# Placement of the w_out block-sum preparation inside the per-head token loop of the GLA phase

A Trainium2 kernel in Tile, reviewed for correctness before it was run.

## The reference

~~~python
import jax, jax.numpy as jnp
from jax import lax
import numpy as np
D_MODEL = 1024
BATCH = 1
SEQ = 1024
DEPTH = 1
D_MIX = 2 * D_MODEL
D_A = D_MIX // 2
D_B = D_MIX - D_A
A_GROUPS = 8
A_GROUP_DIM = D_A // A_GROUPS
A_CHUNK = 128
B_HEADS = 4
B_DK = D_B // 2 // B_HEADS
B_DV = D_B // B_HEADS
B_GATE_RANK = 16
B_GATE_TAU = 16.0
B_CHUNK = 64
D_IN = 3 * D_A + 2 * B_HEADS * B_DK + 2 * D_B + B_GATE_RANK
EPS = 1e-6
kernel_name = "hybrid_gmlp_gla_parallel_heads"
def rmsnorm(x, g):
    xf = x.astype(jnp.float32)
    y = xf * lax.rsqrt(jnp.mean(xf * xf, axis=-1, keepdims=True) + EPS)
    return (y * g.astype(jnp.float32)).astype(x.dtype)
def layernorm(x, g, b):
    xf = x.astype(jnp.float32)
    mu = jnp.mean(xf, axis=-1, keepdims=True)
    xc = xf - mu
    y = xc * lax.rsqrt(jnp.mean(xc * xc, axis=-1, keepdims=True) + EPS)
    return (y * g.astype(jnp.float32) + b.astype(jnp.float32)).astype(x.dtype)
def chunked_sgu(u, v, ln_g, ln_b, w_s, b_s):
    bsz, s = u.shape[:2]
    n = s // A_CHUNK
    vn = layernorm(v, ln_g, ln_b).reshape(bsz, n, A_CHUNK, A_GROUPS, A_GROUP_DIM)
    causal = jnp.tril(jnp.ones((A_CHUNK, A_CHUNK), dtype=bool))
    w = jnp.where(causal[None], w_s, jnp.zeros_like(w_s))
    sp = jnp.einsum('gts,bnsgc->bntgc', w, vn) + b_s.T[None, None, :, :, None]
    return u * sp.reshape(bsz, s, D_A).astype(u.dtype)
def gla_chunked(q, k, v, log_a):
    bsz, s = q.shape[:2]
    n = s // B_CHUNK
    f32 = jnp.float32
    def blk(t, d):
        return t.astype(f32).reshape(bsz, n, B_CHUNK, B_HEADS, d).transpose(0, 3, 1, 2, 4)
    q = blk(q, B_DK) * (B_DK ** -0.5)
    k = blk(k, B_DK)
    v = blk(v, B_DV)
    b = jnp.cumsum(blk(log_a, B_DK), axis=3)
    b_last = b[:, :, :, -1:, :]
    b_ref = b[:, :, :, B_CHUNK // 2 - 1:B_CHUNK // 2, :]
    qe = q * jnp.exp(b - b_ref)
    ke = k * jnp.exp(b_ref - b)
    scores = jnp.einsum('bhncd,bhnsd->bhncs', qe, ke)
    causal = jnp.tril(jnp.ones((B_CHUNK, B_CHUNK), dtype=bool))
    scores = jnp.where(causal, scores, 0.0)
    o_intra = jnp.einsum('bhncs,bhnsv->bhncv', scores, v)
    chunk_kv = jnp.einsum('bhncd,bhncv->bhndv', k * jnp.exp(b_last - b), v)
    decay = jnp.exp(b_last[:, :, :, 0, :])
    def step(state, inp):
        dec, kv = inp
        return dec[..., None] * state + kv, state
    s0 = jnp.zeros((bsz, B_HEADS, B_DK, B_DV), f32)
    _, s_prev = lax.scan(step, s0, (decay.transpose(2, 0, 1, 3), chunk_kv.transpose(2, 0, 1, 3, 4)))
    s_prev = s_prev.transpose(1, 2, 0, 3, 4)
    o_inter = jnp.einsum('bhncd,bhndv->bhncv', q * jnp.exp(b), s_prev)
    o = o_intra + o_inter
    return o.transpose(0, 2, 3, 1, 4).reshape(bsz, s, B_HEADS, B_DV)
def hybrid_layer(x, pre_g, w_in, w_a2, b_a2, a_ln_g, a_ln_b, a_w_s, a_b_s, b_norm_g, w_out, post_g):
    bsz, s, _ = x.shape
    h = rmsnorm(x, pre_g)
    z = jnp.einsum('bsd,de->bse', h, w_in)
    sizes = [D_A, D_A, D_A, B_HEADS * B_DK, B_HEADS * B_DK, D_B, D_B, B_GATE_RANK]
    cuts = np.cumsum(sizes)[:-1].tolist()
    a_u, a_v, a_gate, b_q, b_k, b_v, b_gate, b_lr = jnp.split(z, cuts, axis=-1)
    a_out = chunked_sgu(jax.nn.gelu(a_u, approximate=False), jax.nn.gelu(a_v, approximate=False),
                        a_ln_g, a_ln_b, a_w_s, a_b_s)
    a_out = a_out * jax.nn.silu(a_gate)
    gate_logit = jnp.einsum('bsr,re->bse', b_lr.astype(jnp.float32), w_a2.astype(jnp.float32)) + b_a2.astype(jnp.float32)
    log_a = jax.nn.log_sigmoid(gate_logit) / B_GATE_TAU
    o = gla_chunked(b_q.reshape(bsz, s, B_HEADS, B_DK), b_k.reshape(bsz, s, B_HEADS, B_DK),
                    b_v.reshape(bsz, s, B_HEADS, B_DV), log_a.reshape(bsz, s, B_HEADS, B_DK))
    o = rmsnorm(o, b_norm_g.reshape(B_HEADS, B_DV)).reshape(bsz, s, D_B).astype(x.dtype)
    b_out = o * jax.nn.silu(b_gate)
    mixed = jnp.concatenate([a_out, b_out], axis=-1)
    y = jnp.einsum('bse,ed->bsd', mixed, w_out)
    return x + rmsnorm(y, post_g)
def setup_inputs(seed: int = 0) -> dict:
    key = jax.random.key(seed)
    ks = jax.random.split(key, 13)
    f32 = jnp.float32
    nrm = lambda k, shp, sc: jax.random.normal(k, shp, f32) * sc
    return {
        "x": jax.random.normal(ks[0], (BATCH, SEQ, D_MODEL), f32),
        "pre_norm_g": 1.0 + nrm(ks[1], (DEPTH, D_MODEL), 0.02),
        "w_in": nrm(ks[2], (DEPTH, D_MODEL, D_IN), D_MODEL ** -0.5),
        "w_a2": nrm(ks[3], (DEPTH, B_GATE_RANK, B_HEADS * B_DK), B_GATE_RANK ** -0.5),
        "b_a2": nrm(ks[4], (DEPTH, B_HEADS * B_DK), 0.1),
        "a_ln_g": 1.0 + nrm(ks[5], (DEPTH, D_A), 0.02),
        "a_ln_b": nrm(ks[6], (DEPTH, D_A), 0.02),
        "a_w_s": nrm(ks[7], (DEPTH, A_GROUPS, A_CHUNK, A_CHUNK), A_CHUNK ** -0.5),
        "a_b_s": 1.0 + nrm(ks[8], (DEPTH, A_GROUPS, A_CHUNK), 0.02),
        "b_norm_g": 1.0 + nrm(ks[9], (DEPTH, D_B), 0.02),
        "w_out": nrm(ks[10], (DEPTH, D_MIX, D_MODEL), D_MIX ** -0.5),
        "post_norm_g": 1.0 + nrm(ks[11], (DEPTH, D_MODEL), 0.02),
    }
def reference(x, pre_norm_g, w_in, w_a2, b_a2, a_ln_g, a_ln_b, a_w_s, a_b_s, b_norm_g, w_out, post_norm_g):
    for l in range(DEPTH):
        x = hybrid_layer(x, pre_norm_g[l], w_in[l], w_a2[l], b_a2[l], a_ln_g[l], a_ln_b[l],
                         a_w_s[l], a_b_s[l], b_norm_g[l], w_out[l], post_norm_g[l])
    return x
_first_inputs = setup_inputs
def setup_inputs(seed=0):
    import zlib
    import numpy as np
    out = dict(_first_inputs(seed))
    spreads = {}
    factors = {}
    for name, (base, spread) in spreads.items():
        noise = np.random.default_rng([zlib.crc32(name.encode()), seed]).standard_normal(out[name].shape)
        drawn = base * np.exp(spread * noise) if base else spread * noise
        out[name] = __import__('jax').numpy.asarray(drawn.astype(out[name].dtype))
    for name, factor in factors.items():
        out[name] = (out[name] * factor).astype(out[name].dtype)
    return out
_narrow_inputs = setup_inputs
def setup_inputs(seed=0):
    out = dict(_narrow_inputs(seed))
    wider = {'a_ln_g': 12.0, 'a_ln_b': 12.0, 'a_b_s': 9.49, 'b_norm_g': 5.78, 'post_norm_g': 4.5}
    for name, times in wider.items():
        mean = out[name].mean()
        out[name] = (mean + times * (out[name] - mean)).astype(out[name].dtype)
    return out
_drawn_inputs = setup_inputs
def setup_inputs(seed=0):
    import zlib
    import numpy as np
    out = dict(_drawn_inputs(seed))
    spreads = {}
    factors = {}
    for name, (base, spread) in spreads.items():
        noise = np.random.default_rng([zlib.crc32(name.encode()), seed]).standard_normal(out[name].shape)
        drawn = base * np.exp(spread * noise) if base else spread * noise
        out[name] = __import__('jax').numpy.asarray(drawn.astype(out[name].dtype))
    for name, factor in factors.items():
        out[name] = (out[name] * factor).astype(out[name].dtype)
    return out
~~~

## The kernel before

This version passed the check below.

~~~python
from contextlib import ExitStack
import concourse.bass as bass
import concourse.tile as tile
from concourse import mybir
from concourse.masks import make_identity
from concourse._compat import with_exitstack
F32 = mybir.dt.float32
F32R = mybir.dt.float32r
U8 = mybir.dt.uint8
AF = mybir.ActivationFunctionType
ALU = mybir.AluOpType
PSUM = bass.MemoryType.PSUM
P = 128
S = 1024
D = 1024
NT = S // P
KT = D // P
H = 4
DK = 128
DV = 256
G = 8
CH = 64
TAU = 16.0
EPS = 1e-6
C_U, C_V, C_G = 0, 1024, 2048
C_Q, C_K, C_BV, C_BG, C_LR = 3072, 3584, 4096, 5120, 6144
RANK = 16
@with_exitstack
def hybrid_layer(
    ctx: ExitStack,
    tc: tile.TileContext,
    x: bass.AP,
    pre_g: bass.AP,
    w_in: bass.AP,
    w_a2: bass.AP,
    b_a2: bass.AP,
    ln_g: bass.AP,
    ln_b: bass.AP,
    w_s: bass.AP,
    b_s: bass.AP,
    bn_g: bass.AP,
    w_out: bass.AP,
    post_g: bass.AP,
    out: bass.AP,
):
    nc = tc.nc
    x, out = x[0], out[0]
    pre_g, w_in, w_a2, b_a2 = pre_g[0], w_in[0], w_a2[0], b_a2[0]
    ln_g, ln_b, w_s, b_s = ln_g[0], ln_b[0], w_s[0], b_s[0]
    bn_g, w_out, post_g = bn_g[0], w_out[0], post_g[0]
    def row_bc(v, n):
        return v.rearrange("(o n) -> o n", o=1).to_broadcast([P, n])
    const = ctx.enter_context(tc.tile_pool(name="const", bufs=1))
    wts = ctx.enter_context(tc.tile_pool(name="wts", bufs=1))
    dram = ctx.enter_context(tc.tile_pool(name="dram", bufs=1, space=bass.MemoryType.DRAM))
    hps = ctx.enter_context(ExitStack())
    hp = hps.enter_context(tc.tile_pool(name="hp", bufs=1, side="right", reuse_waits="tile"))
    mixs = ctx.enter_context(ExitStack())
    mixp = mixs.enter_context(tc.tile_pool(name="mixp", bufs=1))
    psum = ctx.enter_context(tc.tile_pool(name="psum", bufs=8, space=PSUM))
    def bank():
        return psum.tile([P, 512], F32, tag="ps", name="ps")
    pending = []
    def later(fn, n=1):
        pending.append([n, fn])
    def tick():
        due = []
        for p in list(pending):
            p[0] -= 1
            if p[0] <= 0:
                pending.remove(p)
                due.append(p[1])
        for fn in due:
            fn()
    ident = const.tile([P, P], F32, name="ident")
    make_identity(nc, ident)
    LINE = 32
    neghalf = const.tile([P, LINE], F32, name="neghalf")
    nc.vector.memset(neghalf, -0.5)
    def rsqrt(dst, mean, more=None):
        if more is None:
            nc.gpsimd.tensor_scalar(out=dst, in0=mean, scalar1=EPS, scalar2=None, op0=ALU.add)
        else:
            nc.gpsimd.tensor_scalar(
                out=dst, in0=mean, scalar1=EPS, scalar2=more, op0=ALU.add, op1=ALU.add
            )
        nc.gpsimd.tensor_tensor(out=dst, in0=dst, in1=neghalf[:, : dst.shape[-1]], op=ALU.pow)
    def split(hi, lo, src, eng=None):
        nc.scalar.copy(out=hi, in_=src)
        (eng or nc.vector).tensor_tensor(out=lo, in0=src, in1=hi.bitcast(F32), op=ALU.subtract)
    def mm3(ps, a, b, start, stop, goes_on=False):
        how = {"skip_group_check": True} if goes_on else {}
        nc.tensor.matmul(ps, a[0], b[0], start=start, stop=False, **how)
        nc.tensor.matmul(ps, a[0], b[1], start=False, stop=False, **how)
        nc.tensor.matmul(ps, a[1], b[0], start=False, stop=stop, **how)
    W = 512
    def granule(shape):
        g = wts.tile([P, 2] + shape, F32R, tag="gr", name="gr", bufs=4)
        return g[:, 0], g[:, 1]
    def raw_tile(shape):
        return wts.tile([P] + shape, F32, tag="raw", name="raw", bufs=3)
    def block_a(cols, before=lambda k2: None, fine=False, early=0):
        got = []
        for k2 in range(KT // 2):
            before(k2)
            raw = raw_tile([2, W])
            c = 0
            for c0, n in cols:
                (nc.scalar if k2 < early else nc.sync).dma_start(
                    raw[:, :, c : c + n],
                    w_in[k2 * 256 : (k2 + 1) * 256, c0 : c0 + n].rearrange("(k p) c -> p k c", p=P),
                )
                c += n
            hi, lo = granule([2, W])
            if fine:
                for j in range(2):
                    split(hi[:, j], lo[:, j], raw[:, j])
            else:
                split(hi, lo, raw)
            got += [(hi[:, j], lo[:, j]) for j in range(2)]
        return got
    def block_b(cols):
        got = []
        for k4 in range(KT // 4):
            raw = raw_tile([4, 256])
            for i, c0 in enumerate(cols):
                nc.sync.dma_start(
                    raw[:, :, i * P : (i + 1) * P],
                    w_in[k4 * 512 : (k4 + 1) * 512, c0 : c0 + P].rearrange("(k p) c -> p k c", p=P),
                )
            hi, lo = granule([4, 256])
            split(hi, lo, raw)
            got += [(hi[:, j], lo[:, j]) for j in range(4)]
        return got
    hTh, hTl = (
        [hp.tile([P, 4, S], F32R, tag="q", name="hT", bufs=4) for _ in range(2)] for _ in range(2)
    )
    hp.tile([P, 56], F32, name="pad")
    def hT(k, cols):
        return hTh[k // 4][:, k % 4, cols], hTl[k // 4][:, k % 4, cols]
    def proj_tok(ts, blk):
        ps = [bank() for _ in ts]
        for k, w in enumerate(blk):
            for p, t in zip(ps, ts):
                mm3(p, hT(k, slice(t * P, (t + 1) * P)), w, k == 0, k == KT - 1)
            if k % 4 == 3:
                tick()
        return ps
    def proj_col(hf, blk, i):
        ps = bank()
        for k, (wh, wl) in enumerate(blk):
            c = slice(i * P, (i + 1) * P)
            mm3(ps, (wh[:, c], wl[:, c]), hT(k, slice(hf * 512, (hf + 1) * 512)), k == 0, k == KT - 1)
            if k % 4 == 3:
                tick()
        return ps
    def slot_b(shape, dt=F32):
        return mixp.tile(shape, dt, tag="mixB", name="mixB", bufs=3)
    v0, sg0 = slot_b([P, NT, DV]), slot_b([P, NT, DV])
    lr_raw = const.tile([P, KT, RANK], F32, name="lr_raw")
    def evac_gate(sg, src, bg):
        nc.scalar.activation(out=sg, in_=src, func=AF.Silu)
        nc.gpsimd.tensor_tensor(out=sg, in0=sg, in1=bg, op=ALU.mult)
    def first_block(ts):
        for t, p in zip(ts, proj_tok(ts, blk)):
            nc.scalar.copy(out=v0[:, t], in_=p[:, 0:DV])
            evac_gate(sg0[:, t], p[:, DV:], bg0)
    with tc.tile_pool(name="pre", bufs=2) as pre:
        xts = {}
        def load(t, n=1):
            xts[t] = pre.tile([P, D], F32, tag="xt", name="xt", bufs=3)
            for i in range(n):
                c = slice(i * D // n, (i + 1) * D // n)
                nc.sync.dma_start(xts[t][:, c], x[t * P : (t + 1) * P, c])
        def prep(t):
            xt = xts.pop(t)
            h = pre.tile([P, D], F32, tag="h", name="h", bufs=2)
            ss = pre.tile([P, LINE], F32, tag="ss", name="ss", bufs=3)
            halves = [slice(j * W, (j + 1) * W) for j in range(2)]
            if t == 0:
                for j, c in enumerate(halves):
                    nc.scalar.activation(
                        out=h[:, c], in_=xt[:, c], func=AF.Square, scale=D ** -0.5, accum_out=ss[:, j : j + 1]
                    )
            else:
                nc.scalar.activation(out=h, in_=xt, func=AF.Square, scale=D ** -0.5, accum_out=ss[:, 0:1])
            rstd = ss[:, 0:1]
            rsqrt(rstd, rstd, ss[:, 1:2] if t == 0 else None)
            for j, c in enumerate(halves):
                nc.vector.scalar_tensor_tensor(
                    out=h[:, c], in0=xt[:, c], scalar=rstd, in1=gain[:, c], op0=ALU.mult, op1=ALU.mult
                )
                pt = bank()
                for k in range(4):
                    kk = 4 * j + k
                    nc.tensor.transpose(pt[:, k * P : (k + 1) * P], h[:, kk * P : (kk + 1) * P], ident)
                ts = slice(t * P, (t + 1) * P)
                split(hTh[j][:, :, ts], hTl[j][:, :, ts], pt.rearrange("p (k c) -> p k c", k=4))
        load(0, 2)
        gain = pre.tile([P, D], F32, name="gain", bufs=1)
        nc.sync.dma_start(gain, row_bc(pre_g, D))
        prep(0)
        blk = block_a(
            ((C_BV, DV), (C_BG, DV)), lambda k2: load(1) if k2 == 2 else None, fine=True, early=2
        )
        load(2)
        bg0 = const.tile([P, DV], F32, tag="bg", name="bg0")
        nc.gpsimd.dma_start(bg0, row_bc(bn_g[0:DV], DV))
        nc.sync.dma_start(
            lr_raw, w_in[:, C_LR : C_LR + RANK].rearrange("(k p) c -> p k c", p=P)
        )
        for t in range(NT - 2):
            first_block((t,))
            if t + 3 < NT:
                load(t + 3)
            if t == 0:
                prep(1)
            prep(t + 2)
    mix_d = dram.tile([2 * H, P, S], F32, name="mix_d")
    wo_d = dram.tile([8, 4, P, 2 * W], F32, name="wo_d")
    def wout_sums(j, half):
        b = mixp.tile([P, 4, 256], F32, tag="wb", name="wb")
        hi = mixp.tile([P, 4, 256], F32R, tag="wh", name="wh")
        for i, (row, col) in enumerate(((8, 0), (8, 1), (0, 0), (0, 1))):
            c = col * W + half * 256
            nc.sync.dma_start(b[:, i], w_out[(row + j) * P : (row + j + 1) * P, c : c + 256])
        def sums():
            sub = lambda out, a, c: nc.vector.tensor_tensor(out=out, in0=a, in1=c, op=ALU.subtract)
            sub(b[:, 0], b[:, 1], b[:, 0])
            sub(b[:, 1], b[:, 3], b[:, 1])
            sub(b[:, 3], b[:, 3], b[:, 0])
            sub(b[:, 2], b[:, 2], b[:, 3])
            split(hi, b.bitcast(F32R), b)
            for part, c in ((hi.bitcast(F32), half * 256), (b, W + half * 256)):
                nc.gpsimd.dma_start(wo_d[j, :, :, c : c + 256].rearrange("i p c -> p i c"), part)
        return sums
    with tc.tile_pool(name="gla", bufs=1) as gp:
        causal = gp.tile([P, P], F32, tag="ks", name="causal")
        nc.gpsimd.memset(causal, 1.0)
        nc.gpsimd.affine_select(
            out=causal, in_=causal, pattern=[[1, P]], base=0, channel_multiplier=-1,
            compare_op=ALU.is_ge, fill=0.0,
        )
        causal_m = gp.tile([P, 4, P], U8, name="causal_m")
        for j in range(4):
            nc.vector.tensor_copy(causal_m[:, j], causal)
        seg = gp.tile([P, 512], F32, name="seg")
        nc.vector.memset(seg, 1.0)
        nc.vector.memset(seg.rearrange("p (n c) -> p n c", c=CH)[:, :, 0:1], 0.0)
        w2_raw = gp.tile([P, 512], F32, tag="ks", name="w2_raw")
        nc.gpsimd.memset(w2_raw, 0.0)
        for i in range(4):
            nc.gpsimd.dma_start(w2_raw[32 * i : 32 * i + RANK], w_a2)
        w2 = gp.tile([P, H * DK], F32R, name="w2")
        nc.scalar.copy(out=w2, in_=w2_raw)
        nc.vector.tensor_tensor(
            out=w2[32:64], in0=w2_raw[32:64], in1=w2[32:64].bitcast(F32), op=ALU.subtract
        )
        ba = gp.tile([P, LINE], F32, name="ba")[:, 0:H]
        nc.gpsimd.dma_start(ba, b_a2.rearrange("(h p) -> p h", p=P))
        scm = gp.tile([P, 4, P], F32, name="scm")
        nc.gpsimd.memset(scm, 0.0)
        w_lr = [gp.tile([P, 4, P], F32R, tag="sc" + i, name="w_lr", bufs=2) for i in "hl"]
        for r, w in enumerate(w_lr):
            nc.gpsimd.memset(w.bitcast(F32), 0.0)
            src = lr_raw[:, 4 * r : 4 * r + 4]
            for i in (0, 1, 3):
                nc.scalar.copy(out=w[:, :, 32 * i : 32 * i + RANK], in_=src)
            nc.gpsimd.tensor_tensor(
                out=w[:, :, 64 : 64 + RANK], in0=src, in1=w[:, :, 0:RANK].bitcast(F32), op=ALU.subtract
            )
        lrT = gp.tile([P, S], F32R, name="lrT")
        for hf in range(2):
            first_block((NT - 2 + hf,))
            pl = bank()
            c = slice(hf * 512, (hf + 1) * 512)
            for k in range(KT):
                for i, part in enumerate(hT(k, c)):
                    nc.tensor.matmul(
                        pl, w_lr[k // 4][:, k % 4], part,
                        start=(k == 0 and i == 0), stop=(k == KT - 1 and i == 1),
                    )
            nc.scalar.copy(out=lrT[:, c], in_=pl)
            nc.vector.tensor_tensor(
                out=lrT[96:128, c], in0=pl[96:128], in1=lrT[96:128, c].bitcast(F32), op=ALU.subtract
            )
        tt = nc.vector.tensor_tensor
        stt = nc.vector.scalar_tensor_tensor
        sc_q = DK ** -0.5
        def gates(hd, hf):
            pz = bank()
            nc.tensor.matmul(
                pz, w2[:, hd * DK : (hd + 1) * DK], lrT[:, hf * 512 : (hf + 1) * 512],
                start=True, stop=True,
            )
            bias = ba[:, hd : hd + 1]
            f = gp.tile([P, 8, CH], F32, tag="f", name="f")
            sp = f.rearrange("p n c -> p (n c)")
            nc.scalar.activation(out=sp, in_=pz, func=AF.Abs, bias=bias)
            m = gp.tile([P, 8, CH], F32, tag="m", name="m")
            mf = m.rearrange("p n c -> p (n c)")
            nc.vector.tensor_scalar(
                out=mf, in0=pz, scalar1=bias, scalar2=0.0, op0=ALU.add, op1=ALU.min
            )
            nc.scalar.activation(out=sp, in_=sp, func=AF.Exp, scale=-1.0)
            nc.scalar.activation(out=sp, in_=sp, func=AF.Ln, bias=1.0)
            tt(out=mf, in0=mf, in1=sp, op=ALU.subtract)
            b = gp.tile([P, 8, CH], F32, tag="b", name="b")
            nc.vector.tensor_tensor_scan(
                out=b.rearrange("p n c -> p (n c)"), data0=seg, data1=mf, initial=0.0,
                op0=ALU.mult, op1=ALU.add,
            )
            d = gp.tile([P, 8, CH], F32, tag="d", name="d")
            tt(
                out=d, in0=b, in1=b[:, :, CH // 2 - 1 : CH // 2].to_broadcast([P, 8, CH]),
                op=ALU.subtract,
            )
            nc.gpsimd.tensor_tensor(
                out=f, in0=b[:, :, CH - 1 : CH].to_broadcast([P, 8, CH]), in1=b, op=ALU.subtract
            )
            ke = gp.tile([P, 8, CH], F32, tag="ke", name="ke")
            nc.scalar.activation(out=ke, in_=d, func=AF.Exp, scale=-1.0 / TAU)
            nc.scalar.activation(out=d, in_=d, func=AF.Exp, scale=1.0 / TAU)
            nc.scalar.activation(out=b, in_=b, func=AF.Exp, scale=1.0 / TAU)
            nc.scalar.activation(out=f, in_=f, func=AF.Exp, scale=1.0 / TAU)
            dec = gp.tile([P, LINE, 1], F32, tag="dec", name="dec", bufs=2)[:, 0:8]
            nc.vector.tensor_copy(dec, b[:, :, CH - 1 : CH])
            dec2 = gp.tile([P, LINE, 1], F32, tag="dec2", name="dec2", bufs=3)[:, 0:4]
            tt(out=dec2, in0=dec[:, 0::2], in1=dec[:, 1::2], op=ALU.mult)
            return b, d, f, ke, dec, dec2, m
        def parts(tag, shape, bufs):
            return [gp.tile(shape, F32R, tag=tag + i, name=tag + i, bufs=bufs) for i in "hl"]
        def qk(hd, got):
            blk = block_b((C_Q + hd * DK, C_K + hd * DK))
            for hf in range(2):
                b, d, f, ke, dec, dec2, m = gates(hd, hf)
                pk = proj_col(hf, blk, 1).rearrange("p (n c) -> p n c", c=CH)
                ks = gp.tile([P, 8, CH], F32, tag="ks", name="ks")
                tt(out=ke, in0=pk, in1=ke, op=ALU.mult)
                tt(out=ks[:, 1::2], in0=pk[:, 1::2], in1=f[:, 1::2], op=ALU.mult)
                tt(out=f[:, 0::2], in0=pk[:, 0::2], in1=f[:, 0::2], op=ALU.mult)
                tt(out=ks[:, 0::2], in0=f[:, 0::2], in1=dec[:, 1::2].to_broadcast([P, 4, CH]), op=ALU.mult)
                qs = m
                pq = proj_col(hf, blk, 0).rearrange("p (n c) -> p n c", c=CH)
                stt(out=d, in0=pq, scalar=sc_q, in1=d, op0=ALU.mult, op1=ALU.mult)
                stt(out=qs[:, 0::2], in0=pq[:, 0::2], scalar=sc_q, in1=b[:, 0::2], op0=ALU.mult, op1=ALU.mult)
                stt(out=b[:, 1::2], in0=pq[:, 1::2], scalar=sc_q, in1=b[:, 1::2], op0=ALU.mult, op1=ALU.mult)
                tt(out=qs[:, 1::2], in0=b[:, 1::2], in1=dec[:, 0::2].to_broadcast([P, 4, CH]), op=ALU.mult)
                qsp = parts("qs", [P, 4, P], 2)
                split(*[p.rearrange("p j c -> p (j c)") for p in qsp], qs.rearrange("p n c -> p (n c)"), nc.gpsimd)
                kst, sc = parts("kst", [P, 4, DK], 2), parts("sc", [P, 4, P], 2)
                def products(b=b, d=d, f=f, ke=ke, ks=ks, kst=kst, sc=sc):
                    pc = bank().rearrange("p (j c) -> p j c", j=4)
                    for j in range(4):
                        c0, c1 = 2 * j, 2 * j + 1
                        nc.tensor.matmul(pc[0:64, j, 0:64], ke[:, c0], d[:, c0], start=True, stop=True)
                        nc.tensor.matmul(pc[64:128, j, 64:128], ke[:, c1], d[:, c1], start=True, stop=True)
                        nc.tensor.matmul(pc[0:64, j, 64:128], f[:, c0], b[:, c1], start=True, stop=True)
                    nc.vector.copy_predicated(scm[0:64], causal_m[0:64], pc[0:64])
                    nc.vector.copy_predicated(
                        scm[64:128, :, 64:128], causal_m[64:128, :, 64:128], pc[64:128, :, 64:128]
                    )
                    split(*sc, scm, nc.gpsimd)
                    pt = bank()
                    for j in range(4):
                        nc.tensor.transpose(
                            pt[:, j * P : (j + 1) * P],
                            ks[:, 2 * j : 2 * j + 2].rearrange("p n c -> p (n c)"), ident,
                        )
                    split(*kst, pt.rearrange("p (j c) -> p j c", j=4))
                later(products, 2 if hf == 0 else 3)
                got.append((qsp, kst, sc, dec2))
        def attend(hd, t, got, v, sg, cur):
            qsp, kst, sc, dec2 = got[t // 4]
            j = t % 4
            po = bank()
            o = po[:, 0:DV]
            prev = cur.get("parts")
            if t < NT - 1:
                pn = bank()[:, 0:DV]
                mm3(pn, [k[:, j] for k in kst], v, True, True)
                if t == 0:
                    cur["st"] = gp.tile([P, DV], F32, tag="st", name="st")
                    nc.vector.tensor_copy(cur["st"], pn)
                else:
                    stt(
                        out=cur["st"], in0=cur["st"], scalar=dec2[:, j], in1=pn,
                        op0=ALU.mult, op1=ALU.add,
                    )
                cur["parts"] = parts("st", [P, DV], 2)
                split(*cur["parts"], cur["st"])
            mm3(o, [s[:, j] for s in sc], v, True, t == 0)
            if t > 0:
                mm3(o, [q[:, j] for q in qsp], prev, False, True)
            e = t % 2
            if e == 0:
                cur["og"] = gp.tile([P, 2, DV], F32, tag="og", name="og", bufs=2)
                cur["oss"] = gp.tile([P, LINE], F32, tag="oss", name="oss", bufs=2)[:, 0:2]
            og, oss = cur["og"], cur["oss"]
            nc.scalar.activation(
                out=og[:, e], in_=o, func=AF.Square, scale=DV ** -0.5, accum_out=oss[:, e : e + 1]
            )
            tt(out=og[:, e], in0=o, in1=sg, op=ALU.mult)
            if e == 1:
                rsqrt(oss, oss)
                for i in range(2):
                    nc.vector.tensor_scalar_mul(og[:, i], og[:, i], oss[:, i : i + 1])
                def out(t=t, og=og, mx=cur["mx"], hd=hd):
                    pt = bank()
                    ptv = pt.rearrange("p (e t c) -> p e t c", t=2, e=2)
                    for i in range(2):
                        for k in range(2):
                            nc.tensor.transpose(ptv[:, k, i], og[:, i, k * P : (k + 1) * P], ident)
                    nc.scalar.copy(
                        out=mx[:, :, (t - 1) * P : (t + 1) * P],
                        in_=pt.rearrange("p (e n) -> p e n", e=2),
                    )
                    if t % 4 == 3:
                        c = slice((t - 3) * P, (t + 1) * P)
                        nc.gpsimd.dma_start(
                            mix_d[2 * hd : 2 * hd + 2, :, c].rearrange("e p c -> p e c"), mx[:, :, c]
                        )
                later(out, 4 if t == NT - 1 else 3)
        def new_mix():
            return {"mx": slot_b([P, 2, S])}
        got = []
        qk(0, got)
        cur = new_mix()
        def first(t, got=got, cur=cur):
            v = parts("v", [P, DV], 2)
            split(*v, v0[:, t], nc.gpsimd)
            attend(0, t, got, v, sg0[:, t], cur)
        for t in range(NT):
            later(lambda t=t: first(t), 1 + t)
        units = [(j, half) for j in range(8) for half in range(2)]
        sums = None
        for hd in range(1, H):
            bg = const.tile([P, DV], F32, tag="bg", name="bg")
            nc.gpsimd.dma_start(bg, row_bc(bn_g[hd * DV : (hd + 1) * DV], DV))
            got = []
            qk(hd, got)
            cur = new_mix()
            blk = block_a(((C_BV + hd * DV, DV), (C_BG + hd * DV, DV)))
            for t in range(NT):
                (pv,) = proj_tok((t,), blk)
                v = parts("v", [P, DV], 2)
                split(*v, pv[:, 0:DV])
                sg = gp.tile([P, DV], F32, tag="sg", name="sg", bufs=2)
                evac_gate(sg, pv[:, DV:], bg)
                later(lambda t=t, got=got, v=v, sg=sg, cur=cur, hd=hd: attend(hd, t, got, v, sg, cur))
                if sums:
                    sums()
                sums = wout_sums(*units.pop(0)) if t < 6 and units else None
        blk = block_a(((C_V, 512),))
        pv_first = []
        for t in range(2):
            pv_first += proj_tok((t,), blk)
    mixs.close()
    vnp = ctx.enter_context(tc.tile_pool(name="vnp", bufs=1))
    vn = [vnp.tile([P, NT, 256], F32, name=f"vn{j}") for j in range(4)]
    def mixed_a(g, hf):
        return vn[g // 2][:, 4 * hf : 4 * hf + 4, (g % 2) * P : (g % 2 + 1) * P]
    with tc.tile_pool(name="sgu", bufs=1) as sp_:
        ht = {
            i: [sp_.tile([P, 4, W], F32R, name=f"ht{i}{p}") for p in "hl"] for i in ("1", "2", "-4")
        }
        for i, kh, hf in (("b11", 0, 0), ("b12", 0, 1), ("3", 0, 1), ("b21", 1, 0), ("b22", 1, 1)):
            ht[i] = [p[kh][:, :, hf * W : (hf + 1) * W] for p in (hTh, hTl)]
        def wide():
            return sp_.tile([P, W], F32, tag="u", name="u", bufs=4)
        vtt = nc.vector.tensor_tensor
        def whole(name, k):
            x = wide()
            vtt(out=x, in0=ht[name][0][:, k].bitcast(F32), in1=ht[name][1][:, k].bitcast(F32), op=ALU.add)
            return x
        def minus(a, b, out):
            vtt(out=out, in0=a, in1=b, op=ALU.subtract)
        def sums_h(k):
            part = lambda i: [p[:, k] for p in ht[i]]
            b11, b12 = whole("b11", k), whole("b12", k)
            minus(b12, b11, b12)
            split(*part("1"), b12)
            b22 = whole("b22", k)
            minus(b22, b12, b22)
            split(*part("2"), b22)
            b21 = whole("b21", k)
            minus(b21, b22, b21)
            split(*part("-4"), b21)
        def third_sum_h(k):
            b22, b12 = whole("b22", k), whole("b12", k)
            minus(b22, b12, b22)
            split(*[p[:, k] for p in ht["3"]], b22)
        sums_at = ((0, 5), (0, 7), (1, 1), (1, 3))
        wsr = wts.tile([P, G, P], F32, tag="raw", name="wsr", bufs=3)
        nc.gpsimd.dma_start(wsr, w_s.rearrange("g t s -> t g s"))
        nc.gpsimd.affine_select(
            out=wsr, in_=wsr, pattern=[[0, G], [-1, P]], base=0, channel_multiplier=1,
            compare_op=ALU.is_ge, fill=0.0,
        )
        q = sp_.tile([P, G, P], F32, name="q")
        nc.gpsimd.dma_start(
            q.rearrange("p g t -> p (g t)"), row_bc(b_s.rearrange("g t -> (g t)"), G * P)
        )
        gb = sp_.tile([P, 4, G], F32, name="gb")
        nc.gpsimd.dma_start(gb[:, 0], ln_g.rearrange("(g p) -> p g", p=P))
        nc.gpsimd.dma_start(gb[:, 1], ln_b.rearrange("(g p) -> p g", p=P))
        stats = sp_.tile([P, NT, 4, 6], F32, name="stats")
        wsT = sp_.tile([P, G, P], F32, name="wsT")
        for i in range(2):
            if i == 1:
                blk = block_a(((C_V + 512, 512),))
            for n, t in enumerate(range(NT) if i == 0 else (4, 5, 6, 7, 0, 1, 2, 3)):
                pv = pv_first[t] if i == 0 and t < 2 else proj_tok((t,), blk)[0]
                for j in range(2):
                    vt = vn[2 * i + j][:, t]
                    nc.scalar.activation(out=vt, in_=pv[:, j * 256 : (j + 1) * 256], func=AF.Gelu)
                    nc.vector.bn_stats(out=stats[:, t, 2 * i + j], in_=vt)
                if (i, n) == (0, 4):
                    for r in range(2):
                        pt = bank()
                        for g in range(4):
                            nc.tensor.transpose(pt[:, g * P : (g + 1) * P], wsr[:, 4 * r + g], ident)
                        nc.scalar.copy(
                            out=wsT[:, 4 * r : 4 * r + 4], in_=pt.rearrange("p (g c) -> p g c", g=4)
                        )
                if (i, n) in sums_at:
                    sums_h(sums_at.index((i, n)))
                if i == 1 and n >= 4:
                    third_sum_h(n - 4)
                if (i, n) == (1, 2):
                    ones = wide()[:, 0:P]
                    nc.vector.memset(ones, 1.0)
                    for r in range(2):
                        pt = bank()
                        nc.tensor.matmul(
                            pt, ones, wsT[:, 4 * r : 4 * r + 4].rearrange("p g t -> p (g t)"),
                            start=True, stop=True,
                        )
                        for g in range(4 * r, 4 * r + 4):
                            nc.vector.scalar_tensor_tensor(
                                out=q[:, g], in0=pt[:, (g % 4) * P : (g % 4 + 1) * P],
                                scalar=gb[:, 1, g : g + 1], in1=q[:, g], op0=ALU.mult, op1=ALU.add,
                            )
        mv = sp_.tile([P, NT, 4], F32, name="mv")[:, :, 0:2]
        for t in range(NT):
            nc.vector.bn_aggr(out=mv[:, t], in_=stats[:, t].rearrange("p a b -> p (a b)"))
        rs = sp_.tile([P, LINE, 1], F32, name="rs")[:, 0:NT]
        rsqrt(rs.rearrange("p t o -> p (t o)"), mv[:, :, 1])
        def norm(j):
            for t in range(NT):
                nc.vector.tensor_scalar(
                    out=vn[j][:, t], in0=vn[j][:, t], scalar1=mv[:, t, 0:1], scalar2=rs[:, t],
                    op0=ALU.subtract, op1=ALU.mult,
                )
        def gating(g):
            for hf in range(2):
                pt = bank().rearrange("p (c t) -> p c t", c=4)
                part = mixed_a(g, hf)
                for c in range(4):
                    nc.tensor.matmul(pt[:, c], part[:, c], wsT[:, g], start=True, stop=True)
                nc.vector.scalar_tensor_tensor(
                    out=part, in0=pt, scalar=gb[:, 0, g : g + 1],
                    in1=q[:, g : g + 1].to_broadcast([P, 4, P]), op0=ALU.mult, op1=ALU.add,
                )
                for u in waiting.pop((g, hf), []):
                    nc.vector.tensor_tensor(out=part, in0=part, in1=u, op=ALU.mult)
            ready.add(g)
        def block_s(g):
            cols = (C_U + g * P, C_G + g * P)
            raws = []
            for kh in range(2):
                raw = raw_tile([4, 2, P])
                for i, c0 in enumerate(cols):
                    nc.sync.dma_start(
                        raw[:, :, i], w_in[kh * 512 : (kh + 1) * 512, c0 : c0 + P].rearrange("(k p) c -> p k c", p=P)
                    )
                raws.append(raw)
            (a11, a21), (a12, a22) = [[r[:, :, i] for i in range(2)] for r in raws]
            got = {}
            def pair(*names):
                hi, lo = granule([2, 4, P])
                for i, n in enumerate(names):
                    got[n] = (hi[:, i], lo[:, i])
                return hi, lo
            hi, lo = pair("a11", "a12")
            split(hi[:, 0], lo[:, 0], a11)
            split(hi[:, 1], lo[:, 1], a12)
            s = raw_tile([2, 4, P])
            vtt(out=s[:, 1], in0=a21, in1=a22, op=ALU.add)
            minus(s[:, 1], a11, s[:, 0])
            split(*pair("s2", "s1"), s)
            minus(a12, s[:, 0], a12)
            minus(a11, a21, a11)
            hi, lo = pair("s3", "s4")
            split(hi[:, 0], lo[:, 0], a11)
            split(hi[:, 1], lo[:, 1], a12)
            hi, lo = pair("a22", "")
            split(hi[:, 0], lo[:, 0], a22)
            return got
        def product_h(ps, a, b, first):
            for k in range(4):
                mm3(ps, [p[:, k] for p in a], [p[:, k] for p in b], first and k == 0, k == 3, not first)
            tick()
        waiting, ready = {}, set()
        norm(0)
        for g in range(G):
            a = block_s(g)
            bx, bz, bw = bank(), bank(), bank()
            done = {}
            def give(hf, u, g=g):
                if g in ready:
                    part = mixed_a(g, hf)
                    vtt(out=part, in0=part, in1=u.rearrange("p (c t) -> p c t", c=4), op=ALU.mult)
                else:
                    waiting.setdefault((g, hf), []).append(u.rearrange("p (c t) -> p c t", c=4))
            product_h(bx, a["a11"], ht["b11"], True)
            c11 = wide()
            nc.scalar.copy(out=c11, in_=bx)
            product_h(bz, a["a12"], ht["b21"], True)
            vtt(out=c11, in0=bz, in1=c11, op=ALU.add)
            if g >= 1:
                gating(g)
            product_h(bx, a["s2"], ht["2"], False)
            c12 = wide()
            nc.scalar.copy(out=c12, in_=bx)
            product_h(bw, a["s1"], ht["1"], True)
            c22 = wide()
            nc.scalar.copy(out=c22, in_=bw)
            product_h(bx, a["s3"], ht["3"], False)
            vtt(out=c22, in0=bx, in1=c22, op=ALU.add)
            if g == 0:
                gating(0)
            product_h(bw, a["s4"], ht["b22"], False)
            vtt(out=c12, in0=bw, in1=c12, op=ALU.add)
            for hf, c in enumerate((c11, c12)):
                nc.scalar.activation(out=c, in_=c, func=AF.Gelu)
                give(hf, c)
            if g in (0, 1, 2):
                norm(g + 1)
            product_h(bx, a["a22"], ht["-4"], False)
            nc.scalar.activation(out=c22, in_=c22, func=AF.Silu)
            give(1, c22)
            c21 = wide()
            nc.scalar.activation(out=c21, in_=bx, func=AF.Silu)
            give(0, c21)
        first_raw = raw_tile([2, W])
        nc.sync.dma_start(first_raw, mix_d[0:2, :, 0:512].rearrange("j p c -> p j c"))
        first_a = granule([2, 4, P])
        split(*[p.rearrange("p j t c -> p j (t c)") for p in first_a], first_raw)
    hps.close()
    with tc.tile_pool(name="outp", bufs=1, side="right", reuse_waits="tile") as op:
        vtt = nc.vector.tensor_tensor
        small = op.tile([P, 4 * LINE], F32, name="small")
        pog = op.tile([P, D], F32, name="pog")
        nc.gpsimd.dma_start(pog, row_bc(post_g, D))
        a12, a22 = ([mixed_a(j, hf) for j in range(8)] for hf in range(2))
        a11 = []
        a21 = []
        def from_mix(j, hf):
            a = op.tile([P, 4, P], F32, name=f"a{hf}{j}")
            nc.sync.dma_start(
                a.rearrange("p t c -> p (t c)"), mix_d[j, :, hf * 512 : (hf + 1) * 512]
            )
            return a
        def left(j, what):
            if what == "a11":
                a11.append(from_mix(j, 0))
                return a11[j]
            if what == "s1":
                a21.append(from_mix(j, 1))
                vtt(out=a21[j], in0=a21[j], in1=a22[j], op=ALU.add)
                return a21[j]
            if what == "s2":
                vtt(out=a11[j], in0=a21[j], in1=a11[j], op=ALU.subtract)
                return a11[j]
            if what == "s4":
                vtt(out=a21[j], in0=a12[j], in1=a11[j], op=ALU.subtract)
                return a21[j]
            if what == "s3":
                vtt(out=a11[j], in0=a22[j], in1=a11[j], op=ALU.subtract)
                return a11[j]
            return {"a12": a12, "a22": a22}[what][j]
        sums_at = {"t1": 0, "t3": 1, "-t4": 2, "t2": 3}
        blocks_at = {"b11": (8, 0), "b21": (0, 0), "b22": (0, 1)}
        def right(j, what):
            if what in sums_at:
                g = wts.tile([P, 2, 2, W], F32R, tag="gr", name="gr", bufs=4)
                nc.sync.dma_start(
                    g.rearrange("p k h c -> p k (h c)").bitcast(F32),
                    wo_d[j : j + 2, sums_at[what]].rearrange("k p c -> p k c"),
                )
                return [(g[:, i, 0], g[:, i, 1]) for i in range(2)]
            row, col = blocks_at[what]
            raw = raw_tile([2, W])
            r = slice((row + j) * P, (row + j + 2) * P)
            nc.sync.dma_start(
                raw, w_out[r, col * W : (col + 1) * W].rearrange("(k p) c -> p k c", p=P)
            )
            hi, lo = granule([2, W])
            split(hi, lo, raw)
            return [(hi[:, i], lo[:, i]) for i in range(2)]
        def product(ps, l, r, first, done=None):
            held = []
            for j in range(8):
                if j % 2 == 0:
                    b = right(j, r)
                if l == "a11" and j < 2:
                    a11.append(from_mix(j, 0))
                    a = [p[:, j] for p in first_a]
                else:
                    a = tuple(op.tile([P, 4, P], F32R, tag="a" + i, name="a" + i, bufs=6) for i in "hl")
                    split(*a, left(j, l))
                held.append((j, a, b[j % 2]))
                if done and j in (4, 5, 6):
                    continue
                for t in range(4):
                    for i, a, bb in held:
                        mm3(ps[t], [m[:, t] for m in a], bb, first and i == 0, i == 7, not first)
                    if done and j == 7:
                        done(t)
                held = []
        def sum_sq(ss, src):
            junk = op.tile([P, W], F32, tag="junk", name="junk")
            nc.scalar.activation(
                out=junk, in_=src, func=AF.Square, scale=D ** -0.5, accum_out=ss
            )
        C0, C1 = slice(0, W), slice(W, D)
        y = [[op.tile([P, D], F32, name=f"y{hf}{t}") for t in range(4)] for hf in range(2)]
        ss = [[small[:, 8 * hf + 2 * t : 8 * hf + 2 * t + 2] for t in range(4)] for hf in range(2)]
        def residual(hf, t):
            xr = op.tile([P, D], F32, tag="xr", name="xr", bufs=4)
            nc.gpsimd.dma_start(xr, x[(4 * hf + t) * P : (4 * hf + t + 1) * P, :])
            return xr
        def finish(hf, t, xr, pieces):
            r = slice((4 * hf + t) * P, (4 * hf + t + 1) * P)
            rstd = small[:, 16 + 4 * hf + t : 17 + 4 * hf + t]
            rsqrt(rstd, ss[hf][t][:, 0:1], ss[hf][t][:, 1:2])
            for i, c in enumerate(pieces):
                nc.vector.scalar_tensor_tensor(
                    out=y[hf][t][:, c], in0=y[hf][t][:, c], scalar=rstd, in1=xr[:, c],
                    op0=ALU.mult, op1=ALU.add,
                )
                (nc.sync, nc.scalar)[i % 2].dma_start(out[r, c], y[hf][t][:, c])
        u = [bank() for _ in range(4)]
        product(u, "a11", "b11", True)
        for t in range(4):
            nc.scalar.copy(out=y[0][t][:, C0], in_=u[t])
        v = [bank() for _ in range(4)]
        product(v, "s1", "t1", True)
        for t in range(4):
            nc.scalar.copy(out=y[1][t][:, C1], in_=v[t])
        product(u, "s2", "t2", False)
        for t in range(4):
            nc.scalar.copy(out=y[0][t][:, C1], in_=u[t])
        product(v, "s4", "b22", False)
        for t in range(4):
            vtt(out=y[0][t][:, C1], in0=v[t], in1=y[0][t][:, C1], op=ALU.add)
            sum_sq(ss[0][t][:, 1:2], y[0][t][:, C1])
        product(u, "s3", "t3", False)
        xrs = [residual(0, t) for t in range(4)]
        op.tile([P, 56], F32, name="pad")
        for t in range(4):
            vtt(out=y[1][t][:, C1], in0=u[t], in1=y[1][t][:, C1], op=ALU.add)
            sum_sq(ss[1][t][:, 1:2], y[1][t][:, C1])
            vtt(out=y[1][t][:, C1], in0=y[1][t][:, C1], in1=pog[:, C1], op=ALU.mult)
        v = [bank() for _ in range(4)]
        product(v, "a12", "b21", True)
        for t in range(4):
            vtt(out=y[0][t][:, C0], in0=v[t], in1=y[0][t][:, C0], op=ALU.add)
            sum_sq(ss[0][t][:, 0:1], y[0][t][:, C0])
            vtt(out=y[0][t], in0=y[0][t], in1=pog, op=ALU.mult)
            finish(0, t, xrs[t], (slice(0, D),))
        xrs = [residual(1, t) for t in range(4)]
        def done(t):
            sum_sq(ss[1][t][:, 0:1], u[t])
            vtt(out=y[1][t][:, C0], in0=u[t], in1=pog[:, C0], op=ALU.mult)
            finish(1, t, xrs[t], (C1, C0))
        product(u, "a22", "-t4", False, done)
_INS = ["x", "pre_norm_g", "w_in", "w_a2", "b_a2", "a_ln_g", "a_ln_b", "a_w_s", "a_b_s",
        "b_norm_g", "w_out", "post_norm_g"]
def kernel(**inputs):
    import numpy as _np
    import concourse.bacc as _bacc
    import concourse.tile as _tile
    from concourse import mybir as _mybir
    from concourse.bass_utils import run_bass_kernel_spmd as _run
    nc = _bacc.Bacc("TRN2", target_bir_lowering=False, num_devices=1)
    arrays, args = {}, []
    for name in _INS:
        a = _np.ascontiguousarray(inputs[name])
        arrays[f"in_{name}_dram"] = a
        args.append(nc.dram_tensor(f"in_{name}_dram", a.shape, _mybir.dt.from_np(a.dtype), kind="ExternalInput").ap())
    args.append(nc.dram_tensor("out_0_dram", (1, S, D), F32, kind="ExternalOutput").ap())
    with _tile.TileContext(nc, schedule_with_timeline_sim=True) as tc:
        hybrid_layer(tc, *args)
    r = _run(nc, [arrays], core_ids=[0])
    return r.results[0]["out_0_dram"]
~~~

## The change

The output projection uses a seven-product block scheme whose right-hand sums of `w_out` are prepared early. They are split into high and low parts and parked in the DRAM tile `wo_d`, while the GLA heads keep TensorE busy. The change moves the slots in which `wout_sums` units are launched within each head's loop of eight token tiles to t = 1 to 5. The first iteration of a head, where `qk` and the `block_a` loads already compete for DMA and VectorE, is left free. Each unit's arithmetic still runs one iteration after its loads.

~~~diff
--- before.py
+++ after.py
@@ -449,9 +449,9 @@
                 evac_gate(sg, pv[:, DV:], bg)
                 later(lambda t=t, got=got, v=v, sg=sg, cur=cur, hd=hd: attend(hd, t, got, v, sg, cur))
                 if sums:
                     sums()
-                sums = wout_sums(*units.pop(0)) if t < 6 and units else None
+                sums = wout_sums(*units.pop(0)) if t in (1,2,3,4,5) and units else None
         blk = block_a(((C_V, 512),))
         pv_first = []
         for t in range(2):
             pv_first += proj_tok((t,), blk)
~~~

## The check

The check is the build for the chip, then a run in the instruction-level simulator with its race detector on. The run must end, and the outputs must be finite and agree with the reference within bounds. The ways it can end:

A. it passes
B. a data race: two accesses to the same memory (SBUF, PSUM or DRAM) that nothing orders, a PSUM bank conflict among them
C. a semaphore race: a wait that different increments can meet, or an increment or clear that is not ordered with a wait and can change what the wait sees
D. deadlock or hang: instructions wait on each other for ever, whether the build finds the cycle, the simulator stops, or the run times out
E. NaN or inf turns up in an output or on the way
F. wrong values: finite, but they differ from the reference by more than the check allows
G. a read of memory that was never written or still holds another tile's data, or an access out of bounds
H. the build refuses the kernel: no space, an operand or instruction that the hardware rules do not allow, or a check of the builder such as low-precision accumulation
I. the chip stops the program with an error

## The review, before the run

**Count of units against slots (least trusted place).** `units = [(j, half) for j in range(8) for half in range(2)]` holds 16 entries. They are consumed only by `sums = wout_sums(*units.pop(0)) if t in (1,2,3,4,5) and units else None`, inside `for hd in range(1, H)`, which makes three trips.

- Before: six slots per head, 18 in all. Heads 1 and 2 took six units each and head 3 took four, so all 16 were done.
- After: five slots per head, 15 in all. The pops cover (0,0) to (7,0).
- Unit (7,1) stays in the list. Nothing after the loop drains `units`.

**Launched units all finish.** A closure made at t is called at t+1 by `if sums: sums()`. The one made at t=5 runs at t=6, after which `sums` becomes None. No closure is lost, and only the sixteenth launch is missing.

**What is left unwritten.** `wout_sums(7, 1)` is the only writer of `wo_d[7, :, :, 256:512]` (high parts) and `wo_d[7, :, :, 768:1024]` (low parts), through `wo_d[j, :, :, c : c + 256]` with c = 256 and c = 768. This holds for all four sums.

**Who reads it.** `right(j, what)` for t1, t2, t3 and -t4 loads `wo_d[j : j + 2, sums_at[what]]` at j = 0, 2, 4, 6. At j = 6 it takes all of `wo_d[7, i]`, including those two column ranges. The first such load is in `product(v, "s1", "t1", True)`.

The tile is partly written, so the dependency tracker finds other writers and the build has no evident reason to object. The simulator holds NaN in the unwritten bytes.

**Propagation.** The loaded `g` goes to `mm3` as moving operand with no arithmetic between.
- For j = 7, `g[:, 1, 0]` and `g[:, 1, 1]` are NaN in columns 256 to 511. Each moving column feeds its own output column, so columns 256 to 511 of all four `v` banks become NaN.
- `nc.scalar.copy(out=y[1][t][:, C1], in_=v[t])` carries them to SBUF.
- The t2 product does the same to `y[0][t][:, C1]`.
- `sum_sq` then makes `ss` NaN and `rsqrt` makes `rstd` NaN. `finish` multiplies whole rows by it, so all 1024 output rows are NaN unless the simulator's finite check stops earlier.

The symptom is therefore NaN on the way. The cause is a read of never-written DRAM, so a report at the load itself is the nearest alternative. A plain wrong value would need finite filler in DRAM.

**Checked and found safe.**
- `wb` and `wh` have one buffer each in `mixp`. Each unit's `sums()` still precedes the next `wout_sums`, so slot order is unchanged and no wait cycle appears.
- `mixs.close()` still follows every write from `wb` and `wh`. The last closure runs at t=6 of head 3.
- Semaphores are generated by Tile. The edit adds no manual wait or increment.
- `wo_d` writes on gpsimd and reads on sync are ordered by the tile's access history for the parts that are written.
- PSUM: `wout_sums` uses no bank. The eight-buffer `ps` rotation and the `later`/`tick` counts are untouched.
- SBUF footprint, shapes and dtypes are the same. Only the iterations in which the unit runs differ.
- The `mix_d` path is complete: each head still writes both of its column halves at t = 3 and t = 7.
- The numerics of the 15 finished units are as before.

**Could something cover the gap?** A fallback in `right` would be needed, but `blocks_at` serves only b11, b21 and b22. No memset of `wo_d` exists. The suspicion stands.

A: 2%, B: 1%, C: 1%, D: 1%, E: 57%, F: 4%, G: 32%, H: 1%, I: 1%.

Forecast: E

## The result

The version produced NaN or inf.

~~~text
NonfiniteError: wo_d_483 has 65536 nan elements, 25%
~~~

## The repair

A later version passed the same check. Against the failing version:

~~~diff
--- before.py
+++ after.py
@@ -87,7 +87,7 @@
         nc.gpsimd.tensor_tensor(out=dst, in0=dst, in1=neghalf[:, : dst.shape[-1]], op=ALU.pow)
     def split(hi, lo, src, eng=None):
         nc.scalar.copy(out=hi, in_=src)
-        (eng or nc.vector).tensor_tensor(out=lo, in0=src, in1=hi.bitcast(F32), op=ALU.subtract)
+        return (eng or nc.vector).tensor_tensor(out=lo, in0=src, in1=hi.bitcast(F32), op=ALU.subtract)
     def mm3(ps, a, b, start, stop, goes_on=False):
         how = {"skip_group_check": True} if goes_on else {}
         nc.tensor.matmul(ps, a[0], b[0], start=start, stop=False, **how)
@@ -232,7 +232,7 @@
             sub(b[:, 2], b[:, 2], b[:, 3])
             split(hi, b.bitcast(F32R), b)
             for part, c in ((hi.bitcast(F32), half * 256), (b, W + half * 256)):
-                nc.gpsimd.dma_start(wo_d[j, :, :, c : c + 256].rearrange("i p c -> p i c"), part)
+                nc.sync.dma_start(wo_d[j, :, :, c : c + 256].rearrange("i p c -> p i c"), part)
         return sums
     with tc.tile_pool(name="gla", bufs=1) as gp:
         causal = gp.tile([P, P], F32, tag="ks", name="causal")
@@ -433,7 +433,6 @@
         for t in range(NT):
             later(lambda t=t: first(t), 1 + t)
         units = [(j, half) for j in range(8) for half in range(2)]
-        sums = None
         for hd in range(1, H):
             bg = const.tile([P, DV], F32, tag="bg", name="bg")
             nc.gpsimd.dma_start(bg, row_bc(bn_g[hd * DV : (hd + 1) * DV], DV))
@@ -444,13 +443,14 @@
             for t in range(NT):
                 (pv,) = proj_tok((t,), blk)
                 v = parts("v", [P, DV], 2)
-                split(*v, pv[:, 0:DV])
+                evac = split(*v, pv[:, 0:DV])
                 sg = gp.tile([P, DV], F32, tag="sg", name="sg", bufs=2)
                 evac_gate(sg, pv[:, DV:], bg)
                 later(lambda t=t, got=got, v=v, sg=sg, cur=cur, hd=hd: attend(hd, t, got, v, sg, cur))
-                if sums:
-                    sums()
-                sums = wout_sums(*units.pop(0)) if t in (1,2,3,4,5) and units else None
+                if t in range(1, 7) and units:
+                    sums = wout_sums(*units.pop(0))
+                    with tc.issue_after(evac.ins):
+                        sums()
         blk = block_a(((C_V, 512),))
         pv_first = []
         for t in range(2):
~~~

## Which parts matter

Each of these was run through the same check:

- only the part of the repair at lines 90 to 90 (from `(eng or nc.vector).tensor_tensor(out=lo, in0=src, in1=hi.bitcast(F32),`) of the failing version: produced NaN or inf, as before
- only the part of the repair at lines 235 to 235 (from `nc.gpsimd.dma_start(wo_d[j, :, :, c : c + 256].rearrange("i p c -> p i`) of the failing version: produced NaN or inf, as before
- only the part of the repair at lines 447 to 447 (from `split(*v, pv[:, 0:DV])`) of the failing version: produced NaN or inf, as before
- the repair without its part at lines 235 to 235 (from `nc.gpsimd.dma_start(wo_d[j, :, :, c : c + 256].rearrange("i p c -> p i`) of the failing version: passed the check
- the repair without its part at lines 436 to 436 (from `sums = None`) of the failing version: passed the check

## Why

**The fault.** The edit takes away one launch slot per head, and nothing else changes to make up for it. The list `units = [(j, half) for j in range(8) for half in range(2)]` holds 16 units. They are taken only by `units.pop(0)` inside `for hd in range(1, H)`, which makes three trips.

- The version before used `if t < 6 and units`: 6 slots a head, 18 in all. Its heads take 6, 6 and 4 units, so all 16 are done.
- The failing version uses `if t in (1,2,3,4,5) and units`: 5 slots a head, 15 in all. The pops run from (0, 0) to (7, 0), and (7, 1) is left in the list. No later line empties it.

The closures are not the problem. One made at t = 5 runs at t = 6 of the same head, so all 15 launched units finish.

**What is missing.** `wout_sums(7, 1)` is the only writer of columns 256 to 511 (high parts) and 768 to 1023 (low parts) of `wo_d[7]`, for all four sums. This follows from `((hi.bitcast(F32), half * 256), (b, W + half * 256))`.

**How the message comes about.** `right` loads `wo_d[j : j + 2, sums_at[what]]`, a view of 2 x 128 x 1024 = 262144 elements. Only the load at j = 6 includes index 7. Within it, 128 x 512 = 65536 elements were never written, which is exactly 25%.

The message therefore counts the elements of one such view, not the whole tile. The whole tile has 4194304 elements with 262144 unwritten, or 6.25%. The report arises where the data is read from `wo_d`, before any product can use it. In code order the first such load is in `product(v, "s1", "t1", True)`. The message fits each of the four sums equally well, so it does not say which load was caught.

**What the repair does.** The new condition `if t in range(1, 7) and units:` gives six slots a head again, 18 in all, so all 16 units are taken. Each unit's `sums()` now runs in the same trip as its launch. This writes the missing columns. It is a cure, not a way of silencing the check.

The runs of parts agree:

- Line 90 alone (the `return` in `split`) and line 447 alone (`evac = split(...)`) each still give NaN. They only supply the instruction that `tc.issue_after(evac.ins)` needs.
- Line 235 alone (`nc.sync` in place of `nc.gpsimd` for the stores) still gives NaN, and the repair passes without it. It has nothing to do with the fault.
- The repair passes without the removal of `sums = None` at line 436, so that line does not matter either.

The block with the new condition was not run alone, and in its printed form it needs the edits at 90 and 447. The strongest evidence on the count is the version before. It differs from the failing one in that single condition, and it passed.

The smallest repair is therefore to restore `t < 6`, which is the version that passed. Keeping the shifted start with `t in range(1, 7)` and the old closure order would also take all 16 units, with the last closure of heads 1 and 2 at t = 7 (not run). Draining `units` after the loop but before `mixs.close()`, calling each unit's closure, would be a further way (not run).

**Not settled.** The runs do not show whether `issue_after` or merging launch and sums into one trip contributes anything to correctness with the shifted start `t in range(1, 7)`. By the count, neither is needed.

## On a chip

Yes, by the code: no instruction writes those columns of `wo_d[7]`, and the loads in `right` would still feed whatever the DRAM holds there to the matmuls of t1, t2, t3 and -t4. From there it reaches the row statistics and so whole output rows. What a chip's memory would contain at that place is not shown, so the harm could be NaN or finite wrong values.

## The review in hindsight

The review found the cause and chose the right letter. The deciding step was the count of 16 units against 15 slots, followed by the search for another place that drains `units` or initialises `wo_d`: "Nothing after the loop drains `units`" and "No memset of `wo_d` exists". It also named the exact unwritten columns and the load at j = 6 that reads them.

The run stopped on a view of `wo_d`, so the chain through `v`, `sum_sq` and `rstd` was not reached. The review allowed for this with "unless the simulator's finite check stops earlier". It had the numbers to go further: 65536 of the 262144 elements in the loaded view, or 25%, follows from the ranges it listed and would have given the size of a report at the load, which it named as the nearest alternative. Its 32% on G was the same cause under another name.

## What to carry to other kernels

When a change alters which trips of a loop launch work from a list, multiply slots per trip by trips and compare the product with the list's length; a guard such as `and units` hides a surplus of slots but does nothing about a shortage. Then find every reader of the buffer the work fills and check that it reads only what was written. A partly written DRAM tile here passed the build and was reported only when the missing part was loaded. The element count and percentage in such a report can point to the size of the view and of the missing slice, though several loads may fit.
